# A change to a kernel

A Trainium2 kernel in raw Bass. Each change is traced through the code before it is run; then its result is given, and at the end why.

## The inputs

From the reference program:

~~~python
D_MODEL = 1024
BATCH = 1
SEQ = 128
DEPTH = 2
DEC_BATCH = 1
DEC_SEQ = 128
PAST_LEN = 128
GRID_W = 64
ROPE_THETA = 10000.0
BLOCK_Q = 128
WINDOW = 128
HD = 64
H_A = 8
NOPE_A = 64
ROPE_A = 32
V_A = 64
Q_LORA = 256
KV_LORA = 128
H_B = 8
KVH_B = 2
H_C = 16
KVH_C = 4
AB_IN = Q_LORA + KV_LORA + ROPE_A + H_B * HD + 2 * KVH_B * HD
AB_OUT = H_A * V_A + H_B * HD
C_IN = H_C * HD + 2 * KVH_C * HD
C_OUT = H_C * HD
N_EXPERTS = 16
N_GROUPS = 4
EXPERTS_PER_GROUP = N_EXPERTS // N_GROUPS
TOP_K = 2
D_EXPERT = 512
ALPHA = (2 * DEPTH) ** 0.25
BETA = (8 * DEPTH) ** -0.25
N_EVEN = (DEPTH + 1) // 2
N_ODD = DEPTH // 2
NEG_INF = -1e30
EPS = 1e-6
kernel_name = "hybrid_mla_swa_gqa_moe_diffusion_step"
~~~

The reference program's inputs, by name, type and shape:

~~~text
x_prompt: float32 [1, 128, 1024]
x_sample: float32 [1, 128, 1024]
c: float32 [1, 1024]
cache_mla_ckv: float32 [1, 1, 128, 128]
cache_mla_kpe: float32 [1, 1, 128, 32]
cache_swa_k: float32 [1, 1, 128, 2, 64]
cache_swa_v: float32 [1, 1, 128, 2, 64]
cache_gqa_k: float32 [1, 1, 128, 4, 64]
cache_gqa_v: float32 [1, 1, 128, 4, 64]
c_ctx: float32 [1024]
w_mod: float32 [2, 1024, 6144]
b_mod: float32 [2, 6144]
ln_g: float32 [2, 2, 1024]
ln_b: float32 [2, 2, 1024]
w_in_ab: float32 [1, 1024, 1184]
mla_q_norm: float32 [1, 256]
mla_w_uq: float32 [1, 256, 768]
mla_kv_norm: float32 [1, 128]
mla_w_ukv: float32 [1, 128, 1024]
swa_sink: float32 [1, 8]
w_out_ab: float32 [1, 1024, 1024]
w_in_c: float32 [1, 1024, 1536]
gqa_q_norm: float32 [1, 64]
gqa_k_norm: float32 [1, 64]
w_out_c: float32 [1, 1024, 1024]
router_w: float32 [1024, 16]
router_bias: float32 [16]
exp_w_gate: float32 [2, 16, 1024, 512]
exp_w_up: float32 [2, 16, 1024, 512]
exp_w_down: float32 [2, 16, 512, 1024]
~~~

## The kernel

This version passes the check below. Parts that the changes do not touch are left out, as marked.

~~~python
from contextlib import ExitStack
import numpy as np
import concourse.bass as bass
from concourse import mybir
F32 = mybir.dt.float32
I32 = mybir.dt.int32
ALU = mybir.AluOpType
ACT = mybir.ActivationFunctionType
AX = mybir.AxisListType
P = 128
G = 2
D = 1024
KD = D // P
DEPTH = 2
# ... lines 15 to 17 left out
ALPHA = (2 * DEPTH) ** 0.25
# ... lines 19 to 25 left out
Z_QB = Z_KPE + ROPE_A
Z_KB = Z_QB + H_B * HD
Z_VB = Z_KB + KVH_B * HD
AB_IN = Z_VB + KVH_B * HD
Z_KC = H_C * HD
Z_VC = Z_KC + KVH_C * HD
C_IN = Z_VC + KVH_C * HD
# ... lines 33 to 37 left out
HALF = 512
BLK = 4096
RING = 10
C_ID, C_TRI, C_ONE, C_SEL, C_BIAS, C_IOTA, C_PRIO, C_LOW, C_COSA, C_SINA, C_COSB, C_SINB = (
    0, 128, 256, 384, 416, 480, 544, 548, 564, 580, 596, 628)
C_FIRST = 660
C_COLS = 676
SMALL_LOADS = 7 * 16
N_MOD = 6 * D // HALF
MOD_PIECES = (range(0, 4), range(4, 8), range(8, 12))
ODD_PAIRS = (4, 6, 8, 10)
EVEN_PAIRS = ((0, 8), (0, 10), (1, 0), (1, 2))
LN_ROW = 32
def shape_constants():
    t = np.zeros((P, C_COLS), np.float32)
    i = np.arange(P)
    t[:, C_ID:C_ID + P] = np.eye(P)
    t[:, C_TRI:C_TRI + P] = i[:, None] < i[None, :]
    t[:, C_ONE:C_ONE + P] = 1.0
    t[:, C_SEL:C_SEL + 32] = (i[:, None] % 32) == np.arange(32)[None, :]
    for l in range(DEPTH):
        for c in range(N_MOD):
            t[l * N_MOD + c, C_BIAS + 32 * l + 2 * c:C_BIAS + 32 * l + 2 * c + 2] = 1.0
    t[:, C_IOTA:C_IOTA + SLOTS] = np.arange(SLOTS)
    t[:, C_PRIO:C_PRIO + N_GRP] = N_GRP - np.arange(N_GRP)
    low = (np.arange(PER_GRP)[None, :] < np.arange(PER_GRP)[:, None])
    t[:, C_LOW:C_LOW + PER_GRP * PER_GRP] = low.reshape(1, -1)
    t[:, C_FIRST:C_FIRST + N_EXP] = SLOTS * np.arange(N_EXP) + 1
    for width, cc, cs in ((ROPE_A, C_COSA, C_SINA), (HD, C_COSB, C_SINB)):
        n_freq = width // 4
        inv = (1.0 / (ROPE_THETA ** (np.arange(n_freq, dtype=np.float32) / n_freq))).astype(np.float32)
        row, col = (i // GRID_W).astype(np.float32), (i % GRID_W).astype(np.float32)
        ang = np.concatenate([row[:, None] * inv, col[:, None] * inv], axis=-1)
        t[:, cc:cc + width // 2] = np.cos(ang)
        t[:, cs:cs + width // 2] = np.sin(ang)
    return t
def expert_blocks(l):
    blocks = [("exp", l, b) for b in range(3 * N_EXP)]
# ... lines 76 to 83 stand in the diff
    order += expert_blocks(1)
    return order
def plan_slots(order):
    held = [("wout", 0, 1), ("lora", 0, 0), ("wout", 0, 0)]
    last_mod = order.index(("mod", 1, 3))
    freed = [b for b in order[:last_mod + 1] if b not in held] + held + order[last_mod + 1:]
    slot_of, slot, uses, total, earlier, landed = {}, [], [0] * RING, [0] * RING, [], []
    for n, b in enumerate(order):
        k = n if n < RING else slot_of[freed[n - RING]]
        slot_of[b] = k
        slot.append(k)
        earlier.append(uses[k])
        uses[k] += 1
        total[k] += {"lora": 32, "exp": 32, "back": 0}.get(b[0], 16)
        landed.append(total[k])
    return slot, earlier, landed
WIN = {0: [(0, Z_QB), (Z_QB, Z_KB), (Z_KB, AB_IN)], 1: [(0, 512), (512, 1024), (1024, 1280), (1280, C_IN)]}
def attention_units(layer):
    units = []
    def add(kind, g, kv):
        for heads in ([(0, 1, 2, 3)] if g == 0 else [(0, 1), (2, 3)]):
            units.append((len(units), kind, g, kv, heads))
    for g in range(G):
        for kv in range(KVH_B if layer == 0 else KVH_C):
            add("gqa", g, kv)
    if layer == 0:
        for g in range(G):
            for quad in range(2):
                add("mla", g, quad)
    return units
def attention_steps(layer):
    make = {0: [("qa", 0), ("kn", 0, 0)], 1: [("va", 0), ("qaT", 0)], 2: [("qa", 1), ("kn", 1, 0)],
            3: [("va", 1), ("qaT", 1)], 4: [("qa", 2), ("kn", 2, 0)], 5: [("kn", 2, 1), ("qaT", 2)],
# ... lines 117 to 135 left out
def unit_chunks(layer, unit):
    _, kind, g, kv, heads = unit
# ... lines 138 to 143 left out
    def use(self, key, bank, n=1):
        assert key not in self.at
        self.at[key] = (bank, self.count[bank])
        self.count[bank] += n
def plan_turns():
    t = Turns()
    t.use(("mod", 0, 0), 7)
    t.use(("lnT",), 5)
    t.use(("modT", 0, 0), 6)
    for l in range(DEPTH):
        for s in range(2):
            for g in range(G):
                for q in range(2):
                    t.use(("hT", l, s, g, q), 2 * g + q)
            if s == 0:
                if l == 0:
                    for b in range(len(WIN[l])):
                        for g in range(G):
                            t.use(("z", l, b, g), (2 * b + g) % 4)
                    t.use(("mod", l, 1), 3)
                else:
                    for g in range(G):
                        for b in range(len(WIN[l])):
# ... lines 167 to 236 left out
def hybrid_backbone(nc, i_, o_):
    turn = plan_turns()
    order = plan_blocks()
    index = {}
    for n, b in enumerate(order):
        index.setdefault(b, n)
    slot, earlier, landed = plan_slots(order)
    lora_n = index[("lora", 0, 0)]
    expert_rows = [nc.dram_tensor(f"expert_rows{l}", (2 * N_AWAY * SLOTS, D), F32, kind="Internal").ap()
                   for l in range(DEPTH)]
    row_pairs = [r.rearrange("(q p) c -> q p c", p=P) for r in expert_rows]
    with ExitStack() as ctx:
# ... lines 249 to 252 left out
        ring = sb("ring", RING * BLK)
        x = sb("x", G * D)[:].rearrange("p (g d) -> p g d", g=G)
        rows = sb("rows", HALF)
        mods = [sb(f"mod{l}", HALF) for l in range(DEPTH)]
# ... lines 257 to 296 left out
        lnT = lnT_flat.rearrange("p (q w t h) -> p t w h q", q=4, w=2, t=2 * DEPTH)
# ... lines 298 to 342 left out
        ov = [{n: sem(f"ov{l}_{n}") for n in (
            "piece0", "piece1", "used", "oh", "xe", "xeT", "e", "hid", "tp", "hp", "ye", "y", "pool", "dve")}
            for l in range(DEPTH)]
        def cst(c, n, rows_=P):
            return const[0:rows_, c:c + n]
        ident = cst(C_ID, P)
        tri = cst(C_TRI, P)
        ones = cst(C_ONE, P)
        def ar(off, n):
            return arena[:, off:off + n]
        hT = ar(0, G * D).rearrange("p (g k t) -> p g k t", g=G, k=KD)
# ... lines 354 to 395 left out
        def got(n, i=None):
            v = landed[n]
            return blk_ready[slot[n]], (v if i is None else i * 32 + v)
# ... lines 399 to 402 left out
        def full(key, e=None):
            b, t = turn[key]
            return filled[b], (t + 1 if e is None else e + (t + 1))
        def saved(key, e=None):
            b, t = turn[key]
            return drained[b], (t + 1 if e is None else e + (t + 1))
        def room(eng, key, e=None):
            b, t = turn[key]
            if e is not None:
                eng.wait_ge(drained[b], e + t)
            elif t > 0:
                eng.wait_ge(drained[b], t)
        def root(key):
            return ROOTS.index(key) + 1
# ... lines 417 to 420 left out
        def pb(key):
            return bank[turn[key][0]]
# ... lines 423 to 437 left out
        uq = block_ap(lora_n)[:, 0:2 * 768].rearrange("p (c n) -> p c n", c=2)
        ukv = block_ap(lora_n)[:, 1536:2560].rearrange("p (h c) -> p h c", h=8)
        def kTa(group, b):
            return ar(HALF * b, HALF) if group % 2 == 0 else z[0][:, b, Z_QB:Z_KB]
        qTa = [v.rearrange("p (h t) -> p h t", h=4) for v in (ar(1024, HALF), block_ap(lora_n)[:, 2560:3072])]
        va = [ar(1536, HALF), block_ap(lora_n)[:, 3072:3584]]
        oT_even = [block_ap(lora_n)[:, 3584 + 256 * b:3840 + 256 * b] for b in range(2)]
        exp_n = [index[("exp", l, 0)] for l in range(DEPTH)]
        last_n = [index[("exp", l, 3 * N_EXP - 6)] for l in range(DEPTH)]
        back_n = [index[("back", l, 0)] for l in range(DEPTH)]
# ... lines 448 to 451 left out
        def _(sp):
            def load_block(n):
                kind, l, b = order[n]
# ... lines 455 to 457 left out
                if kind == "mod":
                    sp.dma_start(dst.rearrange("p (k c) -> p k c", k=KD),
                                 w_mod[l, :, :, b * HALF:(b + 1) * HALF]).then_inc(got(n)[0], 16)
                elif kind == "win":
                    c0, c1 = WIN[l][b]
                    sp.dma_start(dst[:, 0:KD * (c1 - c0)].rearrange("p (k c) -> p k c", k=KD),
                                 w_in[l][:, :, c0:c1]).then_inc(got(n)[0], 16)
                elif kind == "lora":
                    sp.dma_start(uq, i_["mla_w_uq"][0].rearrange("(c p) n -> p c n", p=P)).then_inc(got(n)[0], 16)
                    sp.dma_start(dst[:, 1536:2560], i_["mla_w_ukv"][0]).then_inc(got(n)[0], 16)
                else:
                    sp.dma_start(dst.rearrange("p (k c) -> p k c", k=4),
                                 w_out[l][:, 4 * b:4 * b + 4, :]).then_inc(got(n)[0], 16)
            def load_pair(l, j, i=None):
                n = exp_n[l] + 6 * j if j < N_PAIR - 1 else last_n[l]
                e = l * N_EXP + 2 * j if i is None else i * 6 + (l * N_EXP + 2 * j)
                for t in range(6):
# ... lines 475 to 477 left out
                    if t < 4:
                        half = slice((t % 2) * 4 * F_EXP, (t % 2 + 1) * 4 * F_EXP)
                        sp.dma_start(dst[:, 0], w_gate[e + t // 2, :, half]).then_inc(got(n + t)[0], 16)
                        sp.dma_start(dst[:, 1], w_up[e + t // 2, :, half]).then_inc(got(n + t)[0], 16)
                    else:
                        half = slice(2 * (t - 4), 2 * (t - 4) + 2)
                        for a in range(2):
                            sp.dma_start(dst[:, a].rearrange("p (k c) -> p k c", k=2),
                                         w_down[e + a, :, half]).then_inc(got(n + t)[0], 16)
# ... lines 487 to 489 left out
            def overflow(l):
# ... lines 491 to 493 left out
                with sp.If(most > SLOTS):
                    with sp.Fori(0, N_EXP) as e:
                        with sp.Fori(0, N_CHUNKS - 1) as c:
                            q = (e * (N_CHUNKS - 1) + c) * 12
                            for p in range(12):
                                sp.wait_ge(o["used"], q + (p + 1))
# ... lines 500 to 504 left out
                                sp.dma_start(ov_w[p % 2][:, 0:HALF], a).then_inc(o[f"piece{p % 2}"], 16)
                                sp.dma_start(ov_w[p % 2][:, HALF:D], b).then_inc(o[f"piece{p % 2}"], 16)
# ... lines 507 to 510 left out
            sp.dma_start(rows[0:DEPTH * N_MOD, :], i_["b_mod"].rearrange("l (c n) -> (l c) n", n=HALF)
                         ).then_inc(s_rows, 16)
            for j, name in enumerate(("ln_g", "ln_b")):
                sp.dma_start(rows[LN_ROW + 8 * j:LN_ROW + 8 * j + 8, :],
# ... lines 515 to 519 left out
                        sp.dma_start(x[:, g, :], i_[name][0]).then_inc(s_x, 16)
                if n == 6:
                    for dst, name in ((qn_b, "mla_q_norm"), (kvn_b, "mla_kv_norm"), (sink_b, "swa_sink"),
                                      (cqn_b, "gqa_q_norm"), (ckn_b, "gqa_k_norm")):
                        sp.dma_start(dst[:], i_[name][0].partition_broadcast(P)).then_inc(s_load, 16)
                    sp.dma_start(rbias_b[:], i_["router_bias"].partition_broadcast(P)).then_inc(s_load, 16)
                    sp.dma_start(rw, i_["router_w"].rearrange("(k p) e -> p k e", p=P)).then_inc(s_load, 16)
                    sp.dma_start(cache_c[:, 0:KV_LORA], i_["cache_mla_ckv"][0, 0]).then_inc(s_cache, 16)
                    sp.dma_start(cache_c[:, KV_LORA:KV_LORA + ROPE_A], i_["cache_mla_kpe"][0, 0]).then_inc(s_cache, 16)
                    sp.dma_start(cache_kb, i_["cache_swa_k"][0, 0].rearrange("t h c -> t (h c)")).then_inc(s_cache, 16)
                    sp.dma_start(cache_vb, i_["cache_swa_v"][0, 0].rearrange("t h c -> t (h c)")).then_inc(s_cache, 16)
            load_experts(0)
            overflow(0)
            for n in range(last_n[0] + 6, exp_n[1]):
                load_block(n)
            load_experts(1)
            overflow(1)
            for g, name in enumerate(("y_prompt", "y_sample")):
                for hf in range(2):
                    if g == 0:
                        sp.wait_ge(s_xnew, 4 * DEPTH - 1 + hf)
                    else:
                        sp.wait_ge(*saved(("ln", DEPTH - 1, 1, 1, hf)))
                    cols = slice(hf * HALF, (hf + 1) * HALF)
                    sp.dma_start(o_[name][0][:, cols], x[:, g, cols]).then_inc(s_out, 16)
            sp.wait_ge(s_out, 16 * 10)
        @block.tensor
        def _(pe):
            def bcast(key, lhs_col, rhs):
                room(pe, key)
                nc.tensor.matmul(pb(key)[:], lhs_col.to_broadcast([P, P]), rhs,
                                 start=True, stop=True).then_inc(*fill(key))
            def mod_row(key, l, part, g, hf):
# ... lines 553 to 579 stand in the diff
                    mm = nc.tensor.matmul(pb(key)[:, q * n:(q + 1) * n], src[:, q * P:(q + 1) * P], cst(c0, n),
                                          start=True, stop=True)
                mm.then_inc(*fill(key))
            def mod_columns(l, s):
                turn_rows(("modT", l, s), mods[l], C_SEL + 12 * s, 8)
            def keep_busy(key, n):
                room(pe, key)
                for _ in range(n):
                    nc.tensor.matmul(pb(key)[:], ident, const[:, 0:HALF], start=True, stop=True, skip_group_check=True)
            def modulated(l, s):
                for g in range(s, G):
                    if (l, s) == (0, 0):
                        pe.wait_ge(s_x, 32)
                    else:
                        keep_busy(("hT", l, s, g, 0), 3 if s == 1 else 3 - g)
                        pe.wait_ge(s_xn, G * (2 * l + s - 1) + g + 1)
                    for q in range(2):
                        rows_turned(l, s, g, q)
            def rows_turned(l, s, g, q):
                src = x[:, g] if (l, s) == (0, 0) else norm_rows(l, 0, g) if s == 1 else norm_rows(l - 1, 1, g)
                key = ("hT", l, s, g, q)
                room(pe, key)
                for k in range(4):
                    mm = nc.tensor.transpose(pb(key)[:, k * P:(k + 1) * P],
                                             src[:, (4 * q + k) * P:(4 * q + k + 1) * P], ident)
                    if (l, s, g, q, k) == (1, 1, 1, 0, 0):
                        mm.then_inc(*release(index[("wout", 1, 1)]))
                mm.then_inc(*fill(key))
            def turn_back(l):
                for g in range(G):
                    for q in range(2):
                        key = ("hr", l, g, q)
                        room(pe, key)
                        pe.wait_ge(*saved(("hT", l, 1, g, q)))
                        for k in range(4):
                            mm = nc.tensor.transpose(pb(key)[:, k * P:(k + 1) * P], hT[:, g, 4 * q + k, :], ident)
                        mm.then_inc(*fill(key))
            def project(l):
                for b, (c0, c1) in enumerate(WIN[l]):
                    n = index[("win", l, b)]
                    pe.wait_ge(*got(n))
                    w = block_ap(n)[:, 0:KD * (c1 - c0)].rearrange("p (k c) -> p k c", k=KD)
                    for g in range(G):
                        key = ("z", l, b, g)
                        room(pe, key)
                        if b == 0:
                            pe.wait_ge(*saved(("hT", l, 0, g, 1)))
                            pe.wait_ge(*saved(("hT", l, 0, g, 0)))
                        for k in range(KD):
                            mm = nc.tensor.matmul(pb(key)[:, 0:c1 - c0], hT[:, g, k, :], w[:, k, :],
                                                  start=(k == 0), stop=(k == KD - 1))
                            if b > 0 and (g, k) == (0, 0):
                                mm.then_inc(*release(index[("win", l, b - 1)]))
                        mm.then_inc(*fill(key))
            def project_odd():
                for g in range(G):
                    for b, (c0, c1) in enumerate(WIN[1]):
                        if (g, b) == (1, 3):
                            odd_heads(0)
                        pe.wait_ge(*got(index[("win", 1, b)]))
                        w = block_ap(index[("win", 1, b)])[:, 0:KD * (c1 - c0)].rearrange("p (k c) -> p k c", k=KD)
                        key = ("z", 1, b, g)
                        room(pe, key)
                        if b == 0:
                            pe.wait_ge(*saved(("hT", 1, 0, g, 1)))
                            pe.wait_ge(*saved(("hT", 1, 0, g, 0)))
                        for k in range(KD):
                            mm = nc.tensor.matmul(pb(key)[:, 0:c1 - c0], hT[:, g, k, :], w[:, k, :],
                                                  start=(k == 0), stop=(k == KD - 1))
                            if (g, k) == (1, 0) and b > 0:
                                mm.then_inc(*release(index[("win", 1, b - 1)]))
# ... lines 651 to 663 left out
            def mod_pair(key):
                l, first = EVEN_PAIRS[key[1]] if key[0] == "me" else (1, ODD_PAIRS[key[1]])
                room(pe, key)
                out = pb(key)
                for c in (first, first + 1):
                    n = index[("mod", l, c)]
                    pe.wait_ge(*got(n))
                    w = block_ap(n)
                    for k in range(KD):
                        j = k % 4
                        mm = nc.tensor.matmul(out[32 * j:32 * j + 32, :], cwin[:, k, 24 - 2 * c:56 - 2 * c],
                                              w[:, k * HALF:(k + 1) * HALF],
                                              start=(c == first and k < 4), stop=False, skip_group_check=True)
                    mm.then_inc(*release(n))
                if (l, first) == (1, 0):
                    nc.tensor.matmul(out[0:32, :], cst(C_BIAS + 32, 32, DEPTH * N_MOD), rows[0:DEPTH * N_MOD, :],
                                     start=False, stop=True, skip_group_check=True).then_inc(*fill(key))
                else:
                    nothing = tri[0:DEPTH * N_MOD, 0:1].to_broadcast([DEPTH * N_MOD, 32])
                    nc.tensor.matmul(out[0:32, 0:2], nothing, rows[0:DEPTH * N_MOD, 0:2],
                                     start=False, stop=True, skip_group_check=True).then_inc(*fill(key))
            def early_gate(l, hf):
                pe.wait_ge(*saved(("mc", 0) if l else ("mod", 0, 1)))
# ... lines 687 to 691 left out
            def transposes(key, ins, width=P):
                room(pe, key)
                for j, a in enumerate(ins):
                    mm = nc.tensor.transpose(pb(key)[0:width, j * P:(j + 1) * P], a, ident)
                mm.then_inc(*fill(key))
            def scores(l, unit):
                u, kind, g, kv, heads = unit
                key = ("S", l, u)
                room(pe, key)
# ... lines 701 to 712 left out
                for i, h in enumerate(heads):
# ... lines 714 to 725 left out
                    if (l, u, i) == (1, 0, 0):
                        mm.then_inc(*release(index[("win", 1, 3)]))
                mm.then_inc(*fill(key))
            def turn_probs(l, unit):
                u = unit[0]
                key = ("T", l, u)
                room(pe, key)
                pe.wait_ge(s_p, u + 1 + 12 * l)
                for j in range(4):
                    mm = nc.tensor.transpose(pb(key)[:, j * P:(j + 1) * P], prob[u % 2][:, j * P:(j + 1) * P], ident)
                mm.then_inc(*fill(key))
            def values(l, unit):
                u, kind, g, kv, heads = unit
                key = ("O", l, u)
                room(pe, key)
# ... lines 741 to 759 left out
            begun = {}
            def out_project(l, unit):
                u, _, g, _, _ = unit
                pe.wait_ge(*saved(("O", l, u)))
                for ci, c in enumerate(unit_chunks(l, unit)):
                    n = index[("wout", l, c // 4)]
                    pe.wait_ge(*got(n))
                    w = block_ap(n)
                    first = (l, g) not in begun
                    begun[(l, g)] = begun.get((l, g), 0) + 1
                    for hf in range(2):
                        key = ("y", l, 0, g, hf)
                        if first:
                            room(pe, key)
                        mm = nc.tensor.matmul(pb(key)[:], out_T(l, u)[:, ci * P:(ci + 1) * P],
                                              w[:, (c % 4) * D + hf * HALF:(c % 4) * D + (hf + 1) * HALF],
                                              start=first, stop=(begun[(l, g)] == KD), skip_group_check=True)
                        if (u, ci, hf) == (6 + 2 * l, 0, 0):
                            mm.then_inc(*release(index[("wout", l, 1 - l)]))
                        if begun[(l, g)] == KD:
                            mm.then_inc(*fill(key))
            def mla_keys(key):
                _, group, b = key
                g, quad = group // 2, group % 2
                nk = P * (1 + g)
                per = HALF // nk
                room(pe, key)
                pe.wait_ge(*got(lora_n))
                for i in range(per):
                    mm = nc.tensor.matmul(pb(key)[0:NOPE_A, i * nk:(i + 1) * nk],
                                          ukv[:, 4 * quad + b * per + i, 0:NOPE_A], ckvT[:, P * g:P * g + nk],
                                          start=True, stop=True)
                mm.then_inc(*fill(key))
# ... lines 793 to 798 stand in the diff
                                          start=(c == 0), stop=(c == 1))
                mm.then_inc(*fill(key))
            def mla_values(key):
                g, quad = key[1] // 2, key[1] % 2
                room(pe, key)
                for kt in range(1 + g):
                    mm = nc.tensor.matmul(pb(key)[:, kt * 256:(kt + 1) * 256], ckvT[:, P * (g + kt):P * (g + kt + 1)],
                                          ukv[:, 4 * quad:4 * quad + 4, NOPE_A:NOPE_A + HD], start=True, stop=True)
                mm.then_inc(*fill(key))
            def mla_turn_queries(key):
                group = key[1]
                pe.wait_ge(*saved(("qa", group)))
                if group >= 2:
                    pe.wait_ge(s_qa, group - 1)
                transposes(key, [qa[:, h, :] for h in range(4)], width=QK_A)
            def attention(l):
                if l == 0:
                    pe.wait_ge(*saved(("z", 0, 2, 0)))
                    pe.wait_ge(*saved(("z", 0, 1, 0)))
                    for g in range(G):
                        if g == 1:
                            pe.wait_ge(s_zfin, 1)
                        transposes(("qT", 0, g, 0), [z[0][:, g, Z_QB + j * P:Z_QB + (j + 1) * P] for j in range(4)])
                    pe.wait_ge(s_cache, 64)
                    transposes(("kT", 0, 0), [z[0][:, 0, Z_KB:Z_VB], z[0][:, 1, Z_KB:Z_VB], cache_kb])
                    pe.wait_ge(s_zfin, 2)
                    transposes(("qlatT",), [z[0][:, g, c * P:(c + 1) * P] for g in range(G) for c in range(2)])
                    transposes(("ckvT",), [z[0][:, 0, Z_CKV:Z_KPE], z[0][:, 1, Z_CKV:Z_KPE], cache_c[:, 0:KV_LORA]])
                    transposes(("krT",), [z[0][:, 0, Z_KPE - NOPE_A:Z_QB], z[0][:, 1, Z_KPE - NOPE_A:Z_QB],
                                          cache_c[:, KV_LORA - NOPE_A:KV_LORA + ROPE_A]], width=QK_A)
                    pe.wait_ge(*saved(("qT", 0, 0, 0)))
                    pe.wait_ge(*saved(("qT", 0, 1, 0)))
                    pe.wait_ge(*saved(("kT", 0, 0)))
# ... lines 832 to 840 left out
                    if step[0] == "ht":
                        pe.wait_ge(s_xn, 2 * G * l + 1)
                        rows_turned(l, 1, 0, step[1])
                    elif step[0] in do:
                        do[step[0]](step)
            def gates(l, s):
                pe.wait_ge(*saved(("mc", 3 * s) if l else ("me", 1)))
                for g in range(1 - s, G):
                    for hf in range(2):
                        mod_row(("gate", l, s, g, hf), l, 3 * s + 2, g, hf)
            def ln_rows(l, s):
                if (l, s) == (0, 0):
                    first = pb(("ln", l, s, 0, 0))
                    room(pe, ("ln", l, s, 0, 0))
                    for n in (lora_n, index[("wout", 0, 0)]):
                        nc.tensor.matmul(first[:, 0:2], ident, const[:, 0:2], start=True, stop=True,
                                         skip_group_check=True).then_inc(*release(n))
                ln_row(("ln", l, s, 0, 0), l, s, 0, 0)
                ln_row(("ln", l, s, 1, 0), l, s, 1, 0)
                ln_row(("ln", l, s, 0, 1), l, s, 0, 1)
                ln_row(("ln", l, s, 1, 1), l, s, 1, 1)
            def logits(l, g):
                key = ("logits", l)
                if g == 0:
                    room(pe, key)
                pe.wait_ge(*saved(("hT", l, 1, g, 0)))
                pe.wait_ge(*saved(("hT", l, 1, g, 1)))
                for k in range(KD):
                    mm = nc.tensor.matmul(pb(key)[:, g * N_EXP:(g + 1) * N_EXP], hT[:, g, k, :], rw[:, k, :],
                                          start=(g == 0 and k == 0), stop=(k == KD - 1), skip_group_check=True)
                if g == 1:
                    mm.then_inc(*fill(key))
            def route(l):
# ... lines 874 to 880 stand in the diff
                nc.tensor.matmul(out[:, 16:32], ones, chosen[:, 0:16], start=False, stop=True,
                                 skip_group_check=True).then_inc(*fill(key))
                room(pe, ("all", l))
                everyone = pb(("all", l))[:, 64:80]
                nc.tensor.matmul(everyone, ones, chosen[:, 0:16], start=True, stop=False, skip_group_check=True)
                nc.tensor.matmul(everyone, ones, chosen[:, 16:32], start=False, stop=True,
                                 skip_group_check=True).then_inc(*fill(("all", l)))
                keep_busy(("xe", l, 0), 1)
            def gather(out, onehot, chunks, width):
                for i, k in enumerate(chunks):
                    for g in range(G):
                        mm = nc.tensor.matmul(out[:, i * width:(i + 1) * width], hr[:, g, k * P:(k + 1) * P],
                                              onehot[:, g, 0:width],
                                              start=(g == 0), stop=(g == 1))
                return mm
            def turn_hidden(out):
                for c in range(2):
                    mm = nc.tensor.transpose(out[:, c * P:(c + 1) * P], hid[:, c * P:(c + 1) * P], ident)
                    yield mm
            def turn_onehots(l):
                room(pe, ("ohT", l))
                for i, gated in enumerate((oh[0], oh[1])):
                    for g in range(G):
                        c = i * 256 + g * P
                        mm = nc.tensor.transpose(pb(("ohT", l))[:, c:c + P], gated[:, g, P:2 * P], ident)
                mm.then_inc(*fill(("ohT", l)))
            def gate_up(l, a, n, i, p, b, used):
                key = ("gu", l, a)
                room(pe, key, p)
                for k in range(KD):
                    if k % 4 == 0:
                        pe.wait_ge(*got(n + k // 4, i))
                    w = block_ap(n + k // 4).rearrange("p (w k f) -> p w k f", w=2, k=4)
                    for hf in range(2):
# ... lines 915 to 918 left out
                        if (k, hf) == (0, 0) and used is not None:
                            mm.then_inc(*release(used))
# ... lines 921 to 923 left out
            def hidden_turned(l, a, p, used=None):
                room(pe, ("tp", l), p * 2 + a)
                pe.wait_ge(*saved(("gu", l, a), p))
                for q, mm in enumerate(turn_hidden(pb(("tp", l)))):
                    if q == 0 and used is not None:
                        mm.then_inc(*release(used))
                mm.then_inc(*fill(("tp", l)))
            def down(l, p, n, i, second):
# ... lines 932 to 934 left out
                for h in range(2):
                    pe.wait_ge(*got(n + h, i))
                    w = block_ap(n + h).rearrange("p (a k c) -> p a k c", a=2, k=2)
                    for hf in range(2):
                        key, e = out[hf]
                        if h == 0:
                            room(pe, key, e)
# ... lines 942 to 951 left out
            def pair(l, j, i=None):
# ... lines 953 to 962 left out
                room(pe, ("xe", l, 0), p + 1)
                gather(pb(("xe", l, 0)), ahead, range(0, 4), P).then_inc(*fill(("xe", l, 0)))
                room(pe, ("xe", l, 1), p + 1)
                gather(pb(("xe", l, 1)), ahead, range(4, 6), P)
                room(pe, ("tp", l), p * 2 + 1)
# ... lines 968 to 973 left out
            def spread(l, hf, pair_rows, which, done):
                for g in range(G):
                    key = ("y", l, 1, g, hf)
                    if which == 0:
                        room(pe, key)
                    c = which * 256 + g * P
                    mm = nc.tensor.matmul(pb(key)[:], ohT[:, c:c + P], pair_rows[:, hf * HALF:(hf + 1) * HALF],
                                          start=(which == 0), stop=(which == 1), skip_group_check=True)
# ... lines 982 to 1003 left out
            def experts(l):
# ... lines 1005 to 1008 left out
                for h in range(2):
                    room(pe, ("xe", l, h), 0)
# ... lines 1011 to 1018 left out
            def overflow(l):
# ... lines 1020 to 1022 left out
                with pe.If(most > SLOTS):
# ... lines 1024 to 1027 left out
                    pe.sem_inc(o["used"], 2)
                    with pe.Fori(0, N_EXP) as e:
                        with pe.Fori(0, N_CHUNKS - 1) as c:
# ... lines 1031 to 1034 left out
                            for p in range(12):
                                if p == 8:
# ... lines 1037 to 1039 left out
                                    for g in range(G):
                                        mm = nc.tensor.transpose(bank[6][:, 256 + g * P:256 + (g + 1) * P],
                                                                 oh_ov[:, g, SLOTS:3 * SLOTS], ident)
                                    mm.then_inc(o["tp"], 1)
                                    pe.wait_ge(o["hp"], s + 1)
                                pe.wait_ge(o[f"piece{p % 2}"], s * 192 + (32 * (p // 2) + 32))
                                w = ov_w[p % 2]
                                for hf in range(2):
                                    if p < 8:
                                        mm = nc.tensor.matmul(
                                            bank[4][SLOTS * hf:SLOTS * (hf + 1), :],
                                            xeT[0][:, p * SLOTS:(p + 1) * SLOTS],
                                            w.rearrange("p (w f) -> p w f", w=2)[:, :, hf * 256:(hf + 1) * 256],
                                            start=(p == 0), stop=(p == 7))
                                    else:
                                        kf = p - 8
                                        lhs = hp[:, (kf % 2) * P + (kf // 2) * SLOTS:
                                                 (kf % 2) * P + (kf // 2 + 1) * SLOTS]
                                        mm = nc.tensor.matmul(bank[7][SLOTS * hf:SLOTS * (hf + 1), :], lhs,
                                                              w[:, hf * HALF:(hf + 1) * HALF],
                                                              start=(kf == 0), stop=(kf == 3))
                                mm.then_inc(o["used"], 1)
                            pe.wait_ge(o["ye"], s + 1)
                            for g in range(G):
                                for hf in range(2):
                                    r = SLOTS * hf
                                    mm = nc.tensor.matmul(pb(("y", l, 1, g, hf))[:],
                                                          hp[r:r + SLOTS, 256 + g * P:256 + (g + 1) * P],
                                                          ye_ov[r:r + SLOTS, :], start=False, stop=True,
                                                          skip_group_check=True)
                            mm.then_inc(o["y"], 1)
            for l in range(DEPTH):
                if l == 0:
                    pe.wait_ge(s_rows, 48)
# ... lines 1074 to 1086 stand in the diff
                ln_rows(l, 0)
                if l == 0:
                    pe.wait_ge(s_load, SMALL_LOADS)
                    logits(0, 0)
                modulated(l, 1)
                route(l)
                experts(l)
                overflow(l)
                ln_rows(l, 1)
        @block.vector
        def _(dve):
            ch = Chain(dve, s_dve)
            V = nc.vector
            def mod_ab(l, s):
                key, t = ("modT", l, s), 2 * l + s
                shift, scale = (mod_cols(key)[:, a] for a in range(2))
                a_, b_ = (ab[:, t % 2, a].rearrange("p g (h q) -> p g h q", h=2) for a in range(2))
                sc = sc1.rearrange("p g (h q) -> p g h q", h=2)
                dve.wait_ge(*full(key))
                if t == 0:
                    V.tensor_scalar(a_, scale, 1.0, None, ALU.add)
                    V.tensor_copy(b_, shift).then_inc(*drain(key))
                    dve.wait_ge(*saved(key))
                else:
                    dve.wait_ge(s_lnT, 1)
                    ch.then(V.tensor_scalar(sc, scale, 1.0, None, ALU.add))
                    for g in range(G):
                        V.tensor_tensor(a_[:, g], sc[:, g], lnT[:, t - 1, 0], ALU.mult)
                        last = V.tensor_tensor(b_[:, g], sc[:, g], lnT[:, t - 1, 1], ALU.mult)
                    ch.then(last)
                    V.tensor_tensor(b_, b_, shift, ALU.add).then_inc(*drain(key))
                    dve.wait_ge(*saved(key))
                dve.sem_inc(s_ab, 1)
            def modulated_columns(l, s):
                t = 2 * l + s
                key = ("hT", l, s, 1, 1)
                dve.wait_ge(*full(key))
                for k in range(4, 8):
                    ins = V.tensor_scalar(hT[:, 1, k, :], pb(key)[:, (k - 4) * P:(k - 3) * P], ab[:, t % 2, 0, 1, k:k + 1],
                                          ab[:, t % 2, 1, 1, k:k + 1], ALU.mult, ALU.add)
                ins.then_inc(*drain(key))
            def add_modulation(l, piece):
                key = ("mod", l, piece)
                dve.wait_ge(*full(key))
                V.tensor_tensor(mods[l][:], mods[l][:], pb(key)[:], ALU.add).then_inc(*drain(key))
            def rotate(v, cos, sin, tc, ts):
# ... lines 1133 to 1135 left out
                for a in range(2):
                    V.tensor_tensor(tc[:, :, a], v[:, :, a], cos.unsqueeze(1).to_broadcast([P, n, half]), ALU.mult)
                    last = V.tensor_tensor(ts[:, :, a], v[:, :, a], sin.unsqueeze(1).to_broadcast([P, n, half]),
# ... lines 1139 to 1144 left out
            def normalise_even():
# ... lines 1146 to 1149 left out
                rotate(halves(zz[:, 1, Z_QB:Z_VB], H_B + KVH_B), cst(C_COSB, 32), cst(C_SINB, 32),
# ... lines 1151 to 1159 left out
                ch.then(rotate(halves(zz[:, 1, Z_KPE:Z_QB], 1), cst(C_COSA, 16), cst(C_SINA, 16),
# ... lines 1161 to 1181 left out
            def odd_scaled(g):
# ... lines 1183 to 1185 left out
                ch.then(V.tensor_tensor(v, v, rstd[:, n * g:n * (g + 1)].unsqueeze(2).to_broadcast([P, n, HD]),
                                        ALU.mult))
                ch.then(V.tensor_tensor(v[:, 0:H_C], v[:, 0:H_C],
                                        cqn_b[:].unsqueeze(1).to_broadcast([P, H_C, HD]), ALU.mult))
                ins = V.tensor_tensor(v[:, H_C:n], v[:, H_C:n],
                                      ckn_b[:].unsqueeze(1).to_broadcast([P, KVH_C, HD]), ALU.mult)
# ... lines 1192 to 1195 left out
            def odd_rotated():
                for h0, h1 in ((0, 8), (8, 16), (16, H_C + KVH_C)):
                    last = rotate(halves(z[1][:, 1, h0 * HD:h1 * HD], h1 - h0), cst(C_COSB, 32), cst(C_SINB, 32),
# ... lines 1199 to 1221 left out
                ch.then(V.tensor_reduce(mx[b][:, 0:nh], pb(("S", l, u))[:].rearrange("p (h k) -> p h k", h=nh),
                                        AX.X, ALU.max))
# ... lines 1224 to 1231 left out
            def unit_normalise(l, unit):
# ... lines 1233 to 1239 left out
                V.tensor_tensor(pv, pv, rsum[b][:, 0:nh].unsqueeze(2).to_broadcast([P, nh, HALF // nh]),
                                ALU.mult).then_inc(s_p, 1)
            def attention(l):
                units = attention_units(l)
                for step in attention_steps(l):
# ... lines 1245 to 1254 left out
                    elif name == "qa":
                        dve.wait_ge(*full(step))
                        V.tensor_copy(qa.rearrange("p h c -> p (h c)"), pb(step)[:, 0:4 * QK_A]).then_inc(*drain(step))
                        if u >= 2:
                            dve.wait_ge(*saved(step))
                            v = qa[:, :, NOPE_A:QK_A].rearrange("p h (a c) -> p h a c", a=2)
                            rotate(v, cst(C_COSA, 16), cst(C_SINA, 16), qa_cos, qa_sin).then_inc(s_qa, 1)
# ... lines 1262 to 1268 left out
                    elif name == "me":
                        dve.wait_ge(*full(step))
                        dve.wait_ge(*saved(("mod", 0, 1) if u == 0 else ("me", u - 1)))
# ... lines 1272 to 1354 left out
            def route(l):
                dve.wait_ge(*saved(("logits", l)))
                ch.then(V.tensor_tensor(sel[:].rearrange("p (g e) -> p g e", g=G), aff[:].rearrange(
                    "p (g e) -> p g e", g=G), rbias_b[:].unsqueeze(1).to_broadcast([P, G, N_EXP]), ALU.add))
# ... lines 1359 to 1368 left out
                for g in range(G):
                    last = V.scalar_tensor_tensor(out=gp[:, g], in0=g4[:, g], scalar=gmx[:, g:g + 1],
                                                  in1=cst(C_PRIO, N_GRP), op0=ALU.is_equal, op1=ALU.mult)
                ch.then(last)
                ch.then(V.tensor_reduce(gmx[:], gp, AX.X, ALU.max))
                V.tensor_tensor(gs, gp, gmx[:].unsqueeze(2).to_broadcast([P, G, N_GRP]), ALU.is_equal)
                shape = [P, 8, PER_GRP, PER_GRP]
                sj, si = s4.unsqueeze(2).to_broadcast(shape), s4.unsqueeze(3).to_broadcast(shape)
# ... lines 1377 to 1380 left out
                low = cst(C_LOW, 16).unsqueeze(1).to_broadcast([P, 8, 16])
# ... lines 1382 to 1386 left out
                V.scalar_tensor_tensor(out=c4, in0=c4, scalar=2.0, in1=gsel[:].unsqueeze(2).to_broadcast([P, 8, PER_GRP]),
# ... lines 1388 to 1396 left out
                for a in range(2):
                    for g in range(G):
                        last = V.tensor_scalar(oh[0][:, g, SLOTS * a:SLOTS * (a + 1)], cst(C_IOTA, SLOTS),
# ... lines 1400 to 1404 left out
                V.tensor_tensor(pg[:, 2:4, :], w2, wden[:].unsqueeze(2).to_broadcast([P, G, N_EXP]),
# ... lines 1406 to 1411 left out
            def row_numbers(l):
                n = 2 * N_AWAY
                first = cst(C_FIRST, n).unsqueeze(1).to_broadcast([P, G, n])
# ... lines 1415 to 1424 left out
                for r in range(2):
                    ch.then(V.tensor_tensor(sp_eq, sp_at, k2[:, :, r:r + 1].to_broadcast([P, G, n]),
# ... lines 1427 to 1477 left out
            def overflow(l):
# ... lines 1479 to 1481 left out
                with dve.If(most > SLOTS):
                    with dve.Fori(0, n_over) as s:
                        dve.wait_ge(o["e"], s + 1)
                        hidden(bank[4], o["dve"], s, (o["hid"], 1))
                        dve.wait_ge(o["used"], s * 12 + 14)
                        V.tensor_copy(ye_ov, bank[7][:]).then_inc(o["ye"], 1)
                    dve.wait_ge(o["y"], n_over)
            V.memset(rows[:], 0.0).then_inc(s_zero, 1)
# ... lines 1490 to 1499 left out
            for l in range(DEPTH):
# ... lines 1501 to 1511 left out
        def _(act):
# ... lines 1513 to 1522 left out
            def columns_out(l, s, g, q):
                t, key = 2 * l + s, ("hT", l, s, g, q)
                act.wait_ge(*full(key))
                for k in range(4 * q, 4 * q + 4):
                    ins = A.activation(hT[:, g, k, :], pb(key)[:, (k - 4 * q) * P:(k - 4 * q + 1) * P],
                                       ACT.Identity, bias=ab[:, t % 2, 1, g, k:k + 1],
                                       scale=ab[:, t % 2, 0, g, k:k + 1])
                ins.then_inc(*drain(key))
            def projected(l, b, g):
                c0, c1 = WIN[l][b]
# ... lines 1533 to 1541 left out
            def unit_exp(l, unit):
# ... lines 1543 to 1551 left out
                for i in range(nh):
                    ins = A.activation(prob[b][:, i * nk:(i + 1) * nk], pb(("S", l, u))[:, i * nk:(i + 1) * nk],
                                       ACT.Exp, bias=negm[b][:, i:i + 1], scale=scale, accum_out=sume[b][:, i:i + 1])
# ... lines 1555 to 1637 left out
            def overflow(l):
# ... lines 1639 to 1641 left out
                with act.If(most > SLOTS):
                    with act.Fori(0, n_over) as s:
                        act.wait_ge(o["xe"], s + 1)
                        A.activation(xeT[0][:, 0:HALF], bank[5][:], ACT.Copy).then_inc(o["xeT"], 1)
                        act.wait_ge(o["used"], s * 12 + 10)
# ... lines 1647 to 1651 left out
            for l in range(DEPTH):
                if l == 0:
# ... lines 1654 to 1658 left out
                    copy_out(("mod", 0, 0), mods[0][:])
                if l == 0:
                    modulated(0, 0)
                if l == 0:
                    for b in range(len(WIN[0])):
# ... lines 1664 to 1713 left out
        def _(pool):
# ... lines 1715 to 1719 left out
            def rope_keys():
                pool.wait_ge(*saved(("krT",)))
                for group in range(4):
                    g = group // 2
                    nk = P * (1 + g)
                    for b in range(1 + g):
                        pool.wait_ge(*full(("kn", group, b)))
                        Q.tensor_copy(kTa(group, b)[NOPE_A:QK_A, :].rearrange("p (h t) -> p h t", t=nk),
                                      krT[NOPE_A:QK_A, P * g:P * g + nk].unsqueeze(1).to_broadcast(
                                          [ROPE_A, HALF // nk, nk])).then_inc(s_krb, 1)
            def onehots(dst, a, copies, step):
                iota = cst(C_IOTA, SLOTS)
# ... lines 1732 to 1788 left out
            for l in range(DEPTH):
# ... lines 1790 to 1806 left out
def kernel(**inputs):
# ... lines 1808 to 1821 left out
    return tuple(r.results[0][f"out_{name}"] for name, _ in _OUTS)
~~~

## The check

Each version is built for the chip and then run in the instruction-level simulator with its race detector on. The run must end, and the outputs must be finite and agree with the reference within bounds. A version can fail by a data race, a semaphore race, a deadlock, NaN or inf, wrong values, a read of memory that it has not written, or a refusal by the build. The simulator fills memory that was never written with NaN and refuses most reads of bytes that still belong to an earlier tile.

## Change 1, to the kernel above

~~~diff
--- before.py
+++ after.py
@@ -76,8 +76,9 @@
     return blocks[:-6] + [("back", l, 0)] + blocks[-6:]
 def plan_blocks():
     order = [("mod", 0, c) for c in MOD_PIECES[0]] + [("win", 0, b) for b in range(3)]
-    order += [("mod", 0, c) for c in MOD_PIECES[1]] + [("wout", 0, 1), ("lora", 0, 0)]
-    order += [("mod", 0, c) for c in MOD_PIECES[2]] + [("wout", 0, 0)] + [("mod", 1, c) for c in MOD_PIECES[0]]
+    order += [("mod", 0, c) for c in MOD_PIECES[1]] + [("mod", 0, c) for c in (8, 9)]
+    order += [("lora", 0, 0), ("wout", 0, 1)] + [("mod", 0, c) for c in (10, 11)]
+    order += [("wout", 0, 0)] + [("mod", 1, c) for c in MOD_PIECES[0]]
     order += expert_blocks(0)
     order += [("win", 1, b) for b in range(len(WIN[1]))] + [("mod", 1, c) for p in (1, 2) for c in MOD_PIECES[p]]
     order += [("wout", 1, b) for b in range(2)]
@@ -553,27 +554,37 @@
                 bcast(key, cst(C_SEL + 2 * (2 * part + hf) + g, 1), mods[l][:])
             def ln_row(key, l, s, which, hf):
                 bcast(key, cst(C_ID + LN_ROW + 8 * which + 2 * (2 * l + s) + hf, 1), rows[:])
-            def modulation(l, piece, used=()):
-                key = ("mod", l, piece)
+            def modulation(piece, used=()):
+                key = ("mod", 0, piece)
                 room(pe, key)
                 chunks = MOD_PIECES[piece]
                 out = pb(key)
+                few = DEPTH * N_MOD
+                if piece == 0:
+                    nc.tensor.matmul(out[0:32, :], cst(C_BIAS, 32, few), rows[0:few, :],
+                                     start=True, stop=False, skip_group_check=True)
                 for c in chunks:
-                    n = index[("mod", l, c)]
+                    n = index[("mod", 0, c)]
+                    if piece == 0:
+                        stir(("hT", 0, 0, 0, 0), 10)
                     pe.wait_ge(*got(n))
                     w = block_ap(n)
                     for k in range(KD):
                         j = k % 4
                         mm = nc.tensor.matmul(out[32 * j:32 * j + 32, :], cwin[:, k, 24 - 2 * c:56 - 2 * c],
                                               w[:, k * HALF:(k + 1) * HALF],
-                                              start=(c == chunks[0] and k < 4), stop=False, skip_group_check=True)
+                                              start=(c == chunks[0] and k < 4 and (piece > 0 or k > 0)), stop=False,
+                                              skip_group_check=True)
                         if c == chunks[0] and k < len(used):
                             mm.then_inc(*release(used[k]))
                     mm.then_inc(*release(n))
-                bias = cst(C_BIAS + 32 * l, 32, DEPTH * N_MOD) if piece == 0 else \
-                    tri[0:DEPTH * N_MOD, 0:1].to_broadcast([DEPTH * N_MOD, 32])
-                nc.tensor.matmul(out[0:32, :], bias, rows[0:DEPTH * N_MOD, :],
+                nothing = tri[0:few, 0:1].to_broadcast([few, 32])
+                nc.tensor.matmul(out[0:32, 0:2], nothing, rows[0:few, 0:2],
                                  start=False, stop=True, skip_group_check=True).then_inc(*fill(key))
+            def stir(key, n):
+                room(pe, key)
+                for _ in range(n):
+                    nc.tensor.matmul(pb(key)[:, 0:P], ident, ident, start=True, stop=True, skip_group_check=True)
             def turn_rows(key, src, c0, n):
                 room(pe, key)
                 for q in range(4):
@@ -793,6 +804,7 @@
             def mla_queries(key):
                 g, quad = key[1] // 2, key[1] % 2
                 room(pe, key)
+                pe.wait_ge(*got(lora_n))
                 for c in range(2):
                     mm = nc.tensor.matmul(pb(key)[:, 0:4 * QK_A], qlatT[:, g, c, :],
                                           uq[:, c, 4 * quad * QK_A:4 * (quad + 1) * QK_A],
@@ -874,7 +886,7 @@
                 logits(l, 1)
                 turn_back(l)
                 key = ("pos", l)
-                keep_busy(key, 3)
+                keep_busy(key, 1)
                 pe.wait_ge(s_ch, l + 1)
                 out = pb(key)
                 nc.tensor.matmul(out[:, 0:32], tri, chosen[:], start=True, stop=False, skip_group_check=True)
@@ -1074,13 +1086,13 @@
                     pe.wait_ge(s_const, 16)
                     turn_rows(("lnT",), rows, C_ID + LN_ROW, 16)
                     pe.wait_ge(s_cwin, 1)
-                    modulation(0, 0)
+                    modulation(0)
                     pe.wait_ge(*saved(("mod", 0, 0)))
                     mod_columns(0, 0)
                 modulated(l, 0)
                 if l == 0:
                     project(0)
-                    modulation(0, 1, (index[("win", 0, len(WIN[0]) - 1)],))
+                    modulation(1, (index[("win", 0, len(WIN[0]) - 1)],))
                 else:
                     project_odd()
                 attention(l)
~~~

### Trace

1. The hunks, in order.
 - `plan_blocks`: layer 0 now runs mod 4..7, mod 8, 9, lora, wout 1, mod 10, 11, wout 0, mod(1, 0..3). It touches ring slots, `blk_ready` targets and release counts.
 - `modulation`: loses `l`; for piece 0 the bias matmul moves to the front; the `start` flags of `k == 0` change; the closing matmul becomes a zero product on two columns. Banks of `("mod", 0, piece)`.
 - `stir`: new, ten 128-column matmuls before each chunk of piece 0, in the bank of `("hT", 0, 0, 0, 0)`.
 - `mla_queries`: an added wait on `got(lora_n)`.
 - `route`: `keep_busy(key, 3)` becomes 1, in the bank of `("pos", l)`.
 - Callers become `modulation(0)` and `modulation(1, ...)`.

2. Block numbers. Before: 11 wout(0,1), 12 lora, 13..16 mod 8..11, 17 wout(0,0). After: 0..3 mod 0..3, 4..6 win, 7..10 mod 4..7, 11 and 12 mod 8 and 9, 13 lora, 14 wout(0,1), 15 and 16 mod 10 and 11, 17 wout(0,0), 18..21 mod(1, 0..3), experts from 22. `exp_n[0]` stays 22, and the count stays the same.

3. Slots by `plan_slots`. `freed` starts with 0..12, 15, 16, 18..21 (19 entries), then 14, 13, 17, then 22 onward. Block 10 takes slot 0, 11 slot 1, 12 slot 2. Lora, n = 13, takes `freed[3]` = block 3, slot 3. Block 14 takes slot 4, 15 slot 5, 16 slot 6, 17 slot 7, 18 slot 8, 19 slot 9, 20 slot 0, 21 slot 1. Experts: 22 slot 2, 23 slot 5 (after block 15), 24 slot 6, 25 slot 8, 26 slot 9, 27 slot 0, 28 slot 1, 29 slot 4 (after wout(0,1)), 30 slot 3 (after lora), 31 slot 7. Block 32 follows 22 in slot 2, period ten. Each entry is in `slot_of` before it is needed.

4. Can SP stall in a cycle? Lora needs block 3, released by `modulation(0)`. Block 14 needs win 0, released at `b = 1` of `project`; block 15 needs win 1, released at `b = 2`; block 16 needs win 2, released through `used[0]` in `modulation(1)`. That call needs only blocks 7..10, all ahead of 16. Block 17 needs block 7, released in the same call. Block 21 needs block 11, released by the first even pair; 22 needs 12, also of that pair. Block 29 waits for wout(0,1), released in `out_project` at unit 6, which needs blocks 14 and 17, both loaded earlier. Blocks 30 and 31 need the releases in `ln_rows(0, 0)`. No cycle shows. The load wait itself is in left-out lines, but it is fed from these same tables.

5. Readiness counts. Slot 3: mod 3 gives 16, lora adds 32 by two DMAs, so `landed` is 48. Slot 4: 16 + 16 = 32. The Trainium skill's page on DMA says only a full count proves the data landed, and that two DMAs in flight on one semaphore are a hazard for partial waits; the lora wait asks for the total of both. Mod 3's 16 was awaited before its release, so no earlier wait can be met by lora's increments.

6. Is uq read before it lands, now that lora is behind mod 9? Step 0 lists `("qa", 0)` before `("kn", 0, 0)`, and `mla_keys` used to hold the visible lora wait. The new `pe.wait_ge(*got(lora_n))` precedes the first read of `uq`. `mla_values` follows step 0 on the same queue. The reads are covered.

7. Scratch in the lora block: `qTa[1]`, `va[1]` and `oT_even` use columns 2560..4095, while the lora DMAs write 0..2559, so they are disjoint. The earlier tenant of slot 3 is mod 3, whose readers finish before the first modulation result feeds hT and z. The scratch writers come in attention, behind those results. The next tenant, block 30, waits for the release in `ln_rows`.

8. Piece 0, bias first. Operands are `cst(C_BIAS, 32, 24)` and `rows[0:24, :]`; `s_rows` at 48 and `s_const` at 16 are awaited above the call. It writes 32 partitions × 512 columns with `start=True`. For c = 0: k = 0 has start False on partitions 0..31 and adds; k = 1, 2, 3 start quadrants 1, 2, 3; k = 4..7 add. Could those later starts clear quadrant 0? The Trainium skill's PSUM page gives the zero region on trn2 as the bank by the quadrants written, so no. Chunks 1..3 never start. The bias appears once, as before.

9. The close: `tri[0:24, 0:1]` is i < 0, all zero, so `out[0:32, 0:2]` gains zero. This finite product comes last in PE order, and its increment covers the earlier matmuls, because the Trainium skill's tensor page has matmuls completing in program order. Piece 1 still starts k = 0..3 in four quadrants; its old closing product was zero too. The release for win 2 stays on the first matmul, after which only mod blocks are read.

10. `stir` in bank 0. `2 * g + q` is 0 for that key, and the printed earlier uses are banks 7, 5 and 6, so t is 0 and `room` waits for nothing. Is anyone reading bank 0? Its first fill is the later `rows_turned`, on PE itself, which overwrites columns 0..511 before `fill`. `ident` is 128×128 fp32 in SBUF, already landed. No count moves. The name `stir` is bound before `modulation` runs.

11. `keep_busy(key, 1)` still performs `room`. The following `tri` matmul has `start=True`, columns 0..31, and the `ones` matmul adds on 16..31. Nothing reads the filler, so two fewer change only time.

12. No caller with the old signature shows; `("mod", l, 1)` is planned in layer 0 only, and the odd layer uses `mod_pair`, whose blocks are looked up through `index`. Any fixed slot number in left-out lines cannot be judged; all printed ring uses go through `block_ap(index...)` style lookups.

13. Weighing: the riskiest new access is the read of `uq` from a block loaded later and in another slot, closed by the added lora wait; next is the bias accumulation, closed by per-quadrant clearing. No fault remains in the printed lines, so the forecast is a clean run.

Verdict before the run: it passes the check (chance of passing: 90 in 100).

### Result

The version passed the check. It also gave the right result on a Trainium2 chip.

## Why change 1 passed

A near version failed with a data race:

~~~text
RaceCondition: Single-core race (core 0)
READ(ring) without proper synchronization with prior op WRITE(ring) that updates blk_ready3 to 32, but this READ only waited on blk_ready3 >= 16. The prior op is SDMA packets on HWDGE queue of SP (qSPDynamicHW) engines 0,1,2,3,4,5,6,7,8,9,10,11,12,13,14,15 (#32 on engine 0).
Prior Instruction I-89 :  SP DMACopy wait:S[blk_free3]>=1 out=[dt.float32@ring_set+12288:[[40960, 128], [768, 2], [1, 768]]] in=[dt.float32@in_mla_w_uq_set:[[768, 128], [98304, 2], [1, 768]]] queue=qSPDynamicHW mode=Copy oob_is_err=True cce_op=AluOpType.bypass single_packet=False ant_dge_precooked=True  update:S[blk_ready3]+=16
[cut]
~~~

From that version to this one:

~~~diff
--- before.py
+++ after.py
@@ -805,4 +805,5 @@
                 g, quad = key[1] // 2, key[1] % 2
                 room(pe, key)
+                pe.wait_ge(*got(lora_n))
                 for c in range(2):
                     mm = nc.tensor.matmul(pb(key)[:, 0:4 * QK_A], qlatT[:, g, c, :],
@@ -886,5 +887,5 @@
                 turn_back(l)
                 key = ("pos", l)
-                keep_busy(key, 3)
+                keep_busy(key, 1)
                 pe.wait_ge(s_ch, l + 1)
                 out = pb(key)
~~~

The place most likely to break is the read of `uq` in `mla_queries`. The new order puts `("lora", 0, 0)` at block 13, which takes ring slot 3 after `("mod", 0, 3)`. That slot's semaphore goes 16 for the mod block, then 16 more for each of lora's two DMAs, so `got(lora_n)` asks for 48. Step 0 of attention lists `("qa", 0)` before `("kn", 0, 0)`, and of the two only `mla_keys` had the wait in the printed lines.

The near version lacks `pe.wait_ge(*got(lora_n))` in `mla_queries`. Its message names I-89, the SP DMA from `in_mla_w_uq_set` into `ring_set+12288` that brings `blk_ready3` to 32, against a read of `ring` that had only waited for 16, the count of mod 3. Offset 12288 is 3 × 4096, slot 3. The printed part of the message does not name the reader, but I-89 writes `uq`, the only printed read of `uq` is the matmul in `mla_queries`, and the only wait that the passing version adds stands in front of it. Waiting for 48 covers both lora DMAs. The DMA page of the Trainium skill gives the rule: only the full count proves that the data landed.

The only other line between the two versions, `keep_busy(key, 1)`, drops filler matmuls and keeps its `room`.

The trace in hindsight. The forecast was right. Step 6 decided it: it found `("qa", 0)` ahead of `("kn", 0, 0)` and the added wait ahead of the first `uq` read; steps 3 and 5 gave slot 3 and the counts 16 and 48, which the message's `blk_ready3` values bear out. Step 10 holds as well: `plan_turns` gives `("hT", 0, 0, 0, 0)` the first turn of bank 0, so t is 0 and `room` waits for nothing. Step 4 rested on the left-out load wait and step 12 on left-out ring uses; the pass settles both for the simulator, and the chip gave the right result.

To carry over. When a block's load is moved in the queue or to another ring slot, check that the first consumer in program order, not merely a later one, stands behind a wait that covers every DMA of that block, as here the wait for the slot's full count.
